# A change to a kernel

A Trainium2 kernel in raw Bass. Each change is traced through the code before it is run; then its result is given, and at the end why.

## The inputs

From the reference program:

~~~python
D_MODEL = 1024
BATCH = 1
SEQ = 1024
DEPTH = 1
DEC_BATCH = 8
DEC_SEQ = 4
PAST_LEN = 512
PAGE_SIZE = 128
CONV_W = D_MODEL // 4
POOL_W = D_MODEL // 4
N_HEADS = 8
HEAD_DIM = (D_MODEL - CONV_W - POOL_W) // N_HEADS
NSA_W = N_HEADS * HEAD_DIM
KV_HEADS = 2
GQA_GROUP = N_HEADS // KV_HEADS
KV_W = KV_HEADS * HEAD_DIM
CONV_WIDTH = 31
CONV_BUF = CONV_WIDTH - 1
POOL_WINDOWS = (2, 4, 8, 16)
POOL_GROUP_W = POOL_W // len(POOL_WINDOWS)
POOL_BUF = max(POOL_WINDOWS) - 1
CMP_STRIDE = 16
CMP_BLOCK = 2 * CMP_STRIDE
SLC_BLOCK = 64
SLC_TOPK = 16
WINDOW = 512
Q_BLOCK = 128
NUM_BUCKETS = 32
MAX_DISTANCE = 128
D_FF = -(-(8 * D_MODEL) // (3 * 256)) * 256
EPS = 1e-6
NEG = -1e30
FORCE = 1e4
OFF_POOL = 2 * CONV_W
OFF_Q = OFF_POOL + POOL_W
OFF_KV = OFF_Q + NSA_W
OFF_GATE = OFF_KV + 6 * KV_W
IN_W = OFF_GATE + 3 * N_HEADS
kernel_name = 'hybrid_conv_pool_nsa_decoder_step'
~~~

The reference program's inputs, by name, type and shape:

~~~text
x_prompt: float32 [1, 1024, 1024]
x_sample: float32 [8, 4, 1024]
cache_cmp_kv: float32 [1, 40, 128, 2, 2, 64]
cache_slc_kv: float32 [1, 40, 128, 2, 2, 64]
cache_win_kv: float32 [1, 8, 512, 2, 2, 64]
state_conv: float32 [1, 8, 30, 256]
state_pool: float32 [1, 8, 15, 256]
page_table: int32 [8, 4]
rel_bias: float32 [32, 8]
norm1: float32 [1, 1024]
w_in: float32 [1, 1024, 2072]
conv_dw: float32 [1, 31, 256]
conv_b: float32 [1, 256]
conv_ln_g: float32 [1, 256]
conv_ln_b: float32 [1, 256]
pool_w: float32 [1, 4, 64, 64]
pool_scale: float32 [1, 256]
cmp_pe_k: float32 [1, 32, 64]
cmp_wk: float32 [1, 32, 64, 64]
cmp_pe_v: float32 [1, 32, 64]
cmp_wv: float32 [1, 32, 64, 64]
w_out: float32 [1, 1024, 1024]
norm2: float32 [1, 1024]
w_gu: float32 [1, 1024, 5632]
w_down: float32 [1, 2816, 1024]
final_norm: float32 [1024]
~~~

## The kernel

This version passes the check below. Parts that the changes do not touch are left out, as marked.

~~~python
import math
from contextlib import ExitStack
import numpy as np
import concourse.bass as bass
from concourse import mybir
F32 = mybir.dt.float32
F32R = mybir.dt.float32r
I32 = mybir.dt.int32
ALU = mybir.AluOpType
ACT = mybir.ActivationFunctionType
AX = mybir.AxisListType.X
P = 128
D = 1024
T = 1024
NB, NS = 8, 4
TS = NB * NS
TT = T + TS
NT = T // P
KD = D // P
PAST, PAGE = 512, 128
NPG = PAST // PAGE
CONV_W, POOL_W, NH, HD, KVH = 256, 256, 8, 64, 2
GQ = NH // KVH
CW, CB = 31, 30
PB = 15
WINS = (2, 4, 8, 16)
STRIDE, CBLK, WINDOW = 16, 32, 512
# ... lines 28 to 34 left out
KVC = 6 * KVH * HD
KVG = KVC + 3 * NH
IN_W = OFF_KV + KVG
NCH = TT // 3
GE, UE = CB + NS, PB + NS
# ... lines 40 to 51 left out
C_GM, C_VA, C_IW, C_FX, C_SEL, C_END = 612, 636, 637, 639, 669, 925
CMPN = 15
KC_L = NB * PAST + TT
KC_N = KC_L // STRIDE - 1
# ... lines 56 to 82 left out
        for G in range(2):
# ... lines 84 to 90 left out
        for br in range(3):
# ... lines 92 to 99 left out
def tile_rows(i):
    return P if i < NT else TS
SJOBS = [(G, br) for G in range(2) for br in range(3)]
# ... lines 103 to 109 left out
GROUPS = [(i, g, br) for i in range(NT) for g in range(KVH) for br in (1, 2, 0)]
# ... lines 111 to 113 left out
def g_width(n):
    i, _, br = GROUPS[n]
# ... lines 116 to 118 left out
def steps():
    for n in range(NG + LAG):
        old = n - LAG
        tiles = g_tiles(old) if old >= 0 else []
        for r in range(GQ):
# ... lines 124 to 133 stand in the diff
            keys += [("kp", j + 2, b) for b in range(4)]
        if j >= 0:
            keys += [("P", j, k) for k in range(len(s_groups(j)))]
# ... lines 137 to 142 left out
UNIT = turn_units()
PUNIT = {k: n for n, k in enumerate([k for k in UNIT if k[0] in "Pt"])}
KUNIT = {k: n for n, k in enumerate([k for k in UNIT if k[0] == "kp"])}
NPT = 3
def build(nc, A, out):
    ctx = ExitStack()
    with ctx:
        def sem(name):
            return ctx.enter_context(nc.semaphore(name))
        def sb(name, shape, at=ctx, dt=F32):
            return at.enter_context(nc.sbuf_tensor(name, shape, dt))
# ... lines 154 to 157 left out
        bank = [t[:, 512 * k:512 * k + 512] for t in (psA, psB, psC, psD) for k in range(2)]
        scores = [psA, psB]
        cpk = sb("cpk", [P, C_END])
        avg = sb("avg", [P, P])
        featT = sb("featT", [P, KD, TT])
        gB = sb("gB", [P, D])
        small = sb("small", [P, 64])
        mhalf, epsc = small[:, 0:1], small[:, 1:2]
        stat, ms, rstd = small[:, 2:11], small[:, 11:20], small[:, 20:29]
        convb, lng, lnb, pscale = (small[:, 29 + 2 * k:31 + 2 * k] for k in range(4))
# ... lines 168 to 173 left out
        mid = ExitStack()
        kvtok = sb("kvtok", [P, NT + 1, KVG], mid)
# ... lines 176 to 179 left out
        btab = sb("btab", [P, NH, 256], mid)
        ctab = sb("ctab", [P, NH, CMPN], mid)
# ... lines 182 to 203 stand in the diff
        sqjunk = pl[:, 1, 0:D]
        dflat = dT[:, :, :].rearrange("p c t -> p (c t)")
        rbias, rbias4 = dflat[0:33, 0:NH], dflat[:, 16:16 + NH]
        fvec = dflat[0:NH, 64:64 + BAND]
        tsel = dflat[:, 448:576]
        distt = dflat[0:33, 576:576 + ND + BAND]
# ... lines 210 to 227 stand in the diff
        sprob = [prob[4], prob[5]]
# ... lines 229 to 235 stand in the diff
        fL = sb("fL", [P, KD, TT], dt=F32R)
        wraw = sb("wraw", [P, 2, KD, P])
# ... lines 238 to 251 left out
        scratch = nc.dram_tensor("bias_scratch", [NH, P, BAND], F32, kind="Internal")
        names = (
# ... lines 254 to 263 stand in the diff
            "y_done y_out0 y_out1").split()
        s = {n: sem(n) for n in names}
        cpage = [sem(f"cmp_page{b}") for b in range(NB)]
# ... lines 267 to 272 stand in the diff
            parts = []
            if at < T:
# ... lines 275 to 297 left out
        def _(sp):
# ... lines 299 to 309 left out
            def load_z(m):
                slot, q = wring[:, m % 3], m - len(ZTILES)
                if m >= 3:
                    sp.wait_ge(s["z_mm"], m - 2)
                if q < 0:
                    sp.dma_start(slot, w_in[:, :, ZTILES[m]:ZTILES[m] + P]).then_inc(s[f"w_in{m % 3}"], 32)
                else:
                    for g in range(KVH):
                        c = OFF_Q + HD * (GQ * g + q)
                        sp.dma_start(slot[:, :, HD * g:HD * g + HD], w_in[:, :, c:c + HD]).then_inc(s[f"w_in{m % 3}"], 16)
            for i in range(2):
                load_x(xring[:, i], i).then_inc(s[f"x_in{i}"], 16)
# ... lines 322 to 324 left out
            sp.dma_start(stin[0:120, 2, :], A["state_pool"][0].rearrange("b t c -> (b t) c")).then_inc(s["state_in"], 16)
# ... lines 326 to 328 left out
            with nc.allow_non_contiguous_dma(reason="per-channel vectors"):
                for t, name in ((convb, "conv_b"), (lng, "conv_ln_g"), (lnb, "conv_ln_b"), (pscale, "pool_scale")):
                    sp.dma_start(t, A[name][0].rearrange("(c p) -> p c", p=P)).then_inc(s["chan_in"], 16)
# ... lines 332 to 339 stand in the diff
            sp.dma_start(kvw[:, :, :], w_in[:, :, OFF_KV:]).then_inc(s["kvw_in"], 16)
            sp.wait_ge(s["pzero"], 1)
            for g in range(4):
                r = slice(HD * (g % 2), HD * (g % 2) + HD)
                sp.dma_start(poolbd[r, g // 2, r], A["pool_w"][0, g]).then_inc(s["poolw_in"], 16)
            sp.dma_start(tri[:, :], A["c_tri"]).then_inc(s["tri_in"], 16)
# ... lines 346 to 389 stand in the diff
            def raw(w, par):
                if not (isinstance(w, int) and w < 2):
                    sp.wait_ge(s["wL_done"], w - 1)
                return wraw[:, par]
            for m in range(KD):
                slot = raw(m, m % 2)
# ... lines 396 to 404 left out
            def load_gu(f, w):
                for x in range(2 * FT):
                    c = (x % 2) * DFF + P * (x // 2)
                    sp.dma_start(raw(w + x, x % 2), w_gu[:, :, bass.ds(f * (FT * P) + c, P)]).then_inc(s[f"raw_in{x % 2}"], 48)
# ... lines 409 to 414 left out
            sp.dma_start(gB[:, :], A["final_norm"][None, :].to_broadcast([P, D])).then_inc(s["gain3_in"], 16)
# ... lines 416 to 418 left out
                dst = out["y_prompt"][0, P * i:P * i + P, :] if i < NT else out["y_sample"].rearrange("b t d -> (b t) d")
                sp.dma_start(dst, yo[i % 2][0:n, :]).then_inc(s[f"y_out{i % 2}"], 16)
# ... lines 421 to 426 stand in the diff
                return pe.transpose(dst, src, ident[0:n, 0:n])
            pe.wait_ge(s["const_in"], 16)
            pe.wait_ge(s["table_in"], 16 * 6)
            pe.wait_ge(s["prep"], 1)
            pe.matmul(bank[0][0:NH, 0:BAND], rbias, distt[:, ND:ND + BAND], start=True, stop=True).then_inc(s["table_mm"], 1)
            for c in range(CMPN):
                at = -(CBLK - 1) - STRIDE * (c - 8) - DLO
                mm = pe.matmul(bank[1][:, NH * c:NH * c + NH], distt[:, at:at + P], rbias, start=True, stop=True)
            mm.then_inc(s["table_mm"], 1)
# ... lines 436 to 442 left out
            for c in range(2):
                mm = turn_tile(bank[7][:, 120 * c:120 * c + 120], stin[0:120, 2, P * c:P * c + P], 120)
# ... lines 445 to 447 left out
            def turn_norm(xs, done, filled, eva, evd):
                for i in range(NT + 1):
# ... lines 450 to 454 left out
                    for k in range(KD):
                        b = bank[2 * (i % 2) + k // 4]
                        mm = turn_tile(b[:, P * (k % 4):P * (k % 4) + n], xs[i % 2][0:n, P * k:P * k + P], n)
# ... lines 458 to 461 left out
            for m in range(NZ):
                pe.wait_ge(s[f"w_in{m % 3}"], 32 * (m // 3 + 1))
                if m >= 2:
                    p = m - 2
                    if p < 4:
                        pe.wait_ge(s["glu_done" if p % 2 else "sig_done"], p // 2 + 1)
                    else:
                        pe.wait_ge(s["zc_done"], p - 3)
                for n, (at, w) in enumerate(chunks):
                    for k in range(KD):
# ... lines 472 to 520 stand in the diff
                assert u == nturn[0]
                nturn[0] += 1
                if u >= 2:
                    pe.wait_ge(s["turn_drain"], u - 1)
                for at, n, srcap in parts:
# ... lines 526 to 554 stand in the diff
            for G in range(2):
                mm = pe.matmul(bank[2 + G][:, 0:24], cpk[0:TS, C_SEL + P * G:C_SEL + P * G + P], kvtok[0:TS, NT, KVC:KVG],
                               start=True, stop=True)
            mm.then_inc(s["gate_mm"], 1)
            pe.wait_ge(s["cmp_ev"], 2)
# ... lines 560 to 562 left out
            pe.wait_ge(s["turn_drain"], nturn[0])
            pe.wait_ge(s["gate_ev"], 1)
            pe.wait_ge(s["qbd_done"], 1)
            def score(j):
                i, br = SJOBS[j]
# ... lines 568 to 570 left out
                if br == 0:
# ... lines 572 to 581 stand in the diff
                            r = slice(32 * (b - 1), 32 * b)
                            pe.matmul(sc[r, 0:PAST], qbd[:, i, r], kpT[kb % 2], start=True, stop=True
                                      ).then_inc(s["keys_used"], 1)
                            mm = pe.matmul(sc[r, PAST:PAST + TS], qbd[:, i, r], knewT[:, br - 1, :], start=True, stop=True)
                mm.then_inc(s["score_mm"], 1)
            def values(j, k):
                i, br = SJOBS[j]
                pu = PUNIT[("P", j, k)]
                pt = probT[pu % NPT]
                o = bank[6 + i]
                pe.wait_ge(s["turn_drain"], UNIT[("P", j, k)] + 1)
                if br == 0:
                    mm = pe.matmul(o[:, 0:P], pt[:, 0:P], vctok[:, 1 + i, :], start=True, stop=True)
                else:
                    for b in range(4):
# ... lines 597 to 605 stand in the diff
                            mm = pe.matmul(ob, pt[0:TS, 32 * b:32 * b + 32], kvtok[0:TS, NT, c:c + P],
                                           start=False, stop=True)
                mm.then_inc(s["probT_used"], 1)
# ... lines 609 to 731 left out
        def _(sc_):
# ... lines 733 to 747 left out
            for m in range(NZ):
# ... lines 749 to 751 left out
                if m == 2:
                    sc_.wait_ge(s["glu_done"], 1)
                for n, (at, w) in enumerate(chunks):
# ... lines 755 to 757 left out
                    elif m < len(ZTILES):
                        for lo, hi, dst in ext_cols(uex, m - 4, at, w, PB, UE, PB):
                            srcap = b[:, lo:hi]
                            if lo:
                                srcap = srcap.rearrange("p (b t) -> p b t", t=NS)
                            op = sc_.copy(dst, srcap)
# ... lines 764 to 799 stand in the diff
                assert u == nturn[0]
                nturn[0] += 1
                sc_.wait_ge(s["turn_fill"], u + 1)
# ... lines 803 to 821 stand in the diff
            def drain_keys(j):
                for b_ in range(4):
# ... lines 824 to 826 left out
                    drain(("kp", j, b_), [(kpT[kb % 2], lambda b: b)])
            def drain_prob(j, k):
                pu = PUNIT[("P", j, k)]
                if pu >= NPT:
                    sc_.wait_ge(s["probT_used"], pu - NPT + 1)
# ... lines 832 to 834 left out
            def expo(j):
                G, br = SJOBS[j]
                sc_.wait_ge(s["score_in"], j + 1)
                if j >= 2:
                    sc_.wait_ge(s["turn_fill"], UNIT[("P", j - 2, len(s_groups(j - 2)) - 1)] + 1)
                sc_.activation(sprob[j % 2][:, 0:s_width(j)], scores[j % 2][:, 0:s_width(j)], ACT.Exp,
                               bias=nmax[:, j % 2:j % 2 + 1], accum_out=sums[G][:, br:br + 1]).then_inc(s["exp_done"], 1)
# ... lines 842 to 869 left out
                    sc_.wait_ge(s["turn_fill"], UNIT[("t", old, len(g_tiles(old)) - 1)] + 1)
# ... lines 871 to 896 left out
            def round_w(w, par, nk):
# ... lines 898 to 900 left out
                sc_.copy(wH[:, par, 0:nk, :], wraw[:, par, 0:nk, :]).then_inc(s["wH_done"], 1)
            def squares(base):
                sc_.wait_ge(s["x_add"], 3 * KD * base)
                for i in range(NT + 1):
# ... lines 905 to 907 left out
                        sc_.wait_ge(s["sq3"], at)
# ... lines 909 to 915 stand in the diff
                    round_w(0, 0, KD)
# ... lines 917 to 961 left out
        def _(dve):
            chain = [0]
            def link(op):
                chain[0] += 1
                op.then_inc(s["dve"], 1)
                dve.wait_ge(s["dve"], chain[0])
# ... lines 968 to 1029 left out
            dve.wait_ge(s["glu_done"], 2)
            dve.wait_ge(s["chan_in"], 96)
            dve.wait_ge(s["pzero"], 1)
            dve.wait_ge(s["turn_x"], NT + 1)
            for k in range(CW):
                for c in range(2):
# ... lines 1036 to 1038 left out
                    else:
                        dve.wait_ge(s["dve"], chain[0] - 1)
                        op = dve.scalar_tensor_tensor(out=y, in0=x, scalar=w, in1=y, op0=ALU.mult, op1=ALU.add)
# ... lines 1042 to 1047 stand in the diff
                    r = slice(HD * hp, HD * hp + HD)
                    S = pl[r, hp, :]
# ... lines 1050 to 1052 left out
                    op = dve.scalar_tensor_tensor(
                        out=dT[r, c, T:TT].rearrange("p (b t) -> p b t", t=NS), in0=smp(S, PB + T, UE, PB, NS),
# ... lines 1055 to 1082 stand in the diff
                    dve.wait_ge(s["late_zero"], 2)
                link(dve.tensor_copy(posk[:, kv:kv + 1], bank[kv][:, KC_N - 1:KC_N]))
                dve.tensor_scalar(dst[:, :], bank[kv][:, 0:KC_N - 1], posk[:, kv:kv + 1], None, ALU.add
                                  ).then_inc(s["cmp_ev"], 1)
# ... lines 1087 to 1248 left out
        def _(pool):
            nst = [0]
            def store(dst, src_):
                nst[0] += 1
                pool.dma_start(dst, src_).then_inc(s["stores"], 16)
# ... lines 1254 to 1285 left out
            op.then_inc(s["newcols_done"], 1)
# ... lines 1287 to 1291 left out
            for c in range(2):
                if c:
                    pool.wait_ge(s["pool_d"], 1)
                u = uex[:, c, :]
# ... lines 1296 to 1323 stand in the diff
                for G in range(2):
                    for b_ in range(4):
                        dst = qbd[gp, G, 32 * b_ + 16 * g:32 * b_ + 16 * g + 16].rearrange("p (r t) -> p r t", t=NS)
# ... lines 1327 to 1338 stand in the diff
        "pool_scale", "cmp_pe_k", "cmp_wk", "cmp_pe_v", "cmp_wv", "w_out", "norm2", "w_gu", "w_down", "final_norm"]
_KVR = KVH * HD * 2
# ... lines 1341 to 1348 left out
def kernel(**inputs):
# ... lines 1350 to 1354 left out
    feed, A = {}, {}
    for n, a in arrays.items():
        feed[f"in_{n}"] = a
        A[n] = nc.dram_tensor(f"in_{n}", a.shape, mybir.dt.from_np(a.dtype), kind="ExternalInput").ap()
# ... lines 1359 to 1362 left out
~~~

## The check

Each version is built for the chip and then run in the instruction-level simulator with its race detector on. The run must end, and the outputs must be finite and agree with the reference within bounds. A version can fail by a data race, a semaphore race, a deadlock, NaN or inf, wrong values, a read of memory that it has not written, or a refusal by the build. The simulator fills memory that was never written with NaN and refuses most reads of bytes that still belong to an earlier tile.

## Change 1, to the kernel above

~~~diff
--- before.py
+++ after.py
@@ -124,10 +124,11 @@
             yield (n, r) if n < NG else None, [(old, x) for x in range(len(tiles)) if x * GQ // len(tiles) == r]
 ZTILES = [CONV_W, 0, CONV_W + P, P, OFF_POOL, OFF_POOL + P]
 NZ = len(ZTILES) + GQ
+EARLY_CP = 3
 def turn_units():
-    keys = [("pe", 0), ("pe", 1), ("knew", 0), ("knew", 1)]
-    keys += [("kT", ty, hf) for ty in range(4) for hf in range(2)]
-    keys += [("cp", b, kv) for b in range(NB) for kv in range(2)]
+    keys = [("cp", b, kv) for b in range(EARLY_CP) for kv in range(2)]
+    keys += [("knew", 0), ("knew", 1)] + [("kT", ty, hf) for ty in range(4) for hf in range(2)]
+    keys += [("pe", 0), ("pe", 1)] + [("cp", b, kv) for b in range(EARLY_CP, NB) for kv in range(2)]
     keys += [("vc", x) for x in range(3)]
     for j in range(-2, NSJ):
         if j + 2 < NSJ and SJOBS[j + 2][1] > 0:
@@ -182,22 +183,24 @@
         stab = sb("stab", [P, 320], mid)
         tri = sb("tri", [P, P], mid)
         convw = sb("convw", [P, 2, CW], mid)
+        posr = sb("posr", [32, 2, P], mid)
+        qbd = sb("qbd", [P, 2, P], mid)
         early = ExitStack()
+        ring = sb("ring", [P, 5 * TT], early)
+        wring = ring[:, 0:3 * D].rearrange("p (s k n) -> p s k n", s=3, k=KD)
+        xring = ring[:, 3 * D:5 * D].rearrange("p (s n) -> p s n", s=2)
+        ysq = ring[:, 0:2 * TT].rearrange("p (c t) -> p c t", c=2)
+        ystd = ring[:, 2 * TT:3 * TT]
+        yc = ring[:, 3 * TT:5 * TT].rearrange("p (c t) -> p c t", c=2)
         kvw = sb("kvw", [P, KD, KVG], early)
-        wring = sb("wring", [P, 3, KD, P], early)
-        xring = sb("xring", [P, 2, D], early)
+        dT = sb("dT", [P, 2, TT], early)
+        poolbd = sb("poolbd", [P, 2, P], early)
         ybuf = sb("ybuf", [P, 2, GLU_L], early)
         glu = sb("glu", [P, 2, GLU_L], early)
         uex = sb("uex", [P, 2, U_L], early)
         pl = sb("pl", [P, 2, U_L], early)
-        dT = sb("dT", [P, 2, TT], early)
-        poolbd = sb("poolbd", [P, 2, P], early)
         stin = sb("stin", [P, 4, 256], early)
         newcols = sb("newcols", [P, 4, TS], early)
-        kflat = kvw[:, :, :].rearrange("p k n -> p (k n)")
-        yc = kflat[:, 0:2 * TT].rearrange("p (c t) -> p c t", c=2)
-        ysq = kflat[:, 2 * TT:4 * TT].rearrange("p (c t) -> p c t", c=2)
-        ystd = kflat[:, 4 * TT:5 * TT]
         yflat = ybuf[:, :, :].rearrange("p c n -> p (c n)")
         xn = [yflat[:, 0:D], yflat[:, D:2 * D]]
         sig = pl[:, 0, 0:TT]
@@ -210,18 +213,19 @@
         lastT = stin[0:32, :, :]
         early.close()
         late = ExitStack()
-        ckT = sb("ckT", [P, KC_L], late)
-        cvT = sb("cvT", [P, KC_L], late)
-        cmpw = sb("cmpw", [P, 2, 8, P], late)
         pages = sb("pages", [P, 8, NPG, 256], late)
         probTb = sb("probTb", [P, NPT, 512], late)
-        qbd = sb("qbd", [P, 2, P], late)
         kcT = sb("kcT", [P, KC_N - 1], late)
         vcT = sb("vcT", [P, KC_N - 1], late)
         vctok = sb("vctok", [P, 3, P], late)
-        posr = sb("posr", [32, 2, P], late)
         probT = [probTb[:, k, :] for k in range(NPT)]
-        late.close()
+        rawkv = ExitStack()
+        cmpw = sb("cmpw", [P, 3, 8, P], rawkv)
+        behind = (5 * TT + KD * KVG + 2 * TT + 2 * P) - (8 * NPG * 256 + NPT * 512 + 2 * (KC_N - 1) + 3 * P + 24 * P)
+        sb("gap", [P, behind], rawkv)
+        ckT = sb("ckT", [P, KC_L], rawkv)
+        cvT = sb("cvT", [P, KC_L], rawkv)
+        rawkv.close()
         late2 = ExitStack()
         probs = sb("probs", [P, SLOTS, T], late2)
         prob = [probs[:, k, :] for k in range(SLOTS)]
@@ -229,7 +233,11 @@
         kpT = [prob[6][:, 512 * k:512 * k + 512] for k in range(2)]
         osmp = [prob[7][:, P * k:P * k + P] for k in range(2)]
         gjunk = prob[7][:, 256:304]
+        def page_slot(pj, b):
+            return pages[:, 4 * pj + b] if pj < 2 else \
+                prob[8 * (pj - 2) + b].rearrange("p (n c) -> p n c", n=NPG)
         late2.close()
+        late.close()
         mid.close()
         xt = sb("xt", [P, NT + 1, D])
         fH = sb("fH", [P, KD, TT], dt=F32R)
@@ -254,10 +262,10 @@
             "const_in table_in gain_in x_in0 x_in1 state_in w_in0 w_in1 w_in2 kvw_in ptab_in chan_in poolw_in "
             "tri_in table_mm table_ev fvec_ev fvec_out btab_in tsel_done prep "
             "sq_done ms_done rstd_done xn_done turn_x evac_xa evac_xd state_turn state_ev "
-            "z_mm sig_done glu_done zc_done kv_mm kv_ev gates_done valid_done "
+            "z_mm sig_done glu_done zc_done kv_mm kv_ev gates_done valid_done last_out "
             "dve pool pairsum pool_used pool_d conv_done mean_mm yc_done sq2_done var_mm std_done inv_done norm_done "
             "mix_done pool_mm newcols_done last_turn last_ev stores pzero "
-            "late_zero turn_fill turn_drain page_in0 page_in1 cmpw_in0 cmpw_in1 cmpw_used cmp_mm pos_done cmp_ev posr_in "
+            "late_zero turn_fill turn_drain page_in0 page_in1 page_in2 page_in3 cmpw_in0 cmpw_in1 cmpw_in2 cmpw_used cmp_mm pos_done cmp_ev posr_in "
             "gate_mm gate_ev qbd_done score_mm score_in exp_done probT_used keys_used out_done rec_done scaled o_ev "
             "x2_in mixH_done mixL_done raw_in0 raw_in1 wH_done wL_done unit_mm back_ev back_turn x_add "
             "sq3 ms3 rstd3 xn3 turn3 evac3a evac3d silu_done hid_done aH_done aL_done y_add gain2_in gain3_in "
@@ -267,6 +275,7 @@
         block = ctx.enter_context(nc.Block())
         chunks = [(NCH * n, NCH) for n in range(3)]
         lnchunks = [(0, 512), (512, 512), (T, TS)]
+        POOL_BANKS = ((0, 1, 2), (3, 6, 7))
         def smp(t, L, ext, lo, n):
             return t[:, L:].rearrange("p (b g) -> p b g", g=ext)[:, :, lo:lo + n]
         def ext_cols(t, c, at, w, start, ext, lo):
@@ -332,8 +341,6 @@
                 for c in range(2):
                     sp.dma_start(convw[:, c, :], A["conv_dw"][0].rearrange("k (c p) -> c p k", p=P)[c]
                                  ).then_inc(s["chan_in"], 16)
-            page = [[sp.value_load(A["page_table"][b:b + 1, n:n + 1], min_val=0, max_val=NPHYS - 1)
-                     for n in range(NPG)] for b in range(NB)]
             for i in range(2, NT + 1):
                 sp.wait_ge(s["xn_done"], i - 1)
                 load_x(xring[:, i % 2], i).then_inc(s[f"x_in{i % 2}"], 16)
@@ -346,44 +353,58 @@
             sp.wait_ge(s["fvec_out"], 16)
             band = bass.AP(tensor=scratch, offset=P - 1, ap=[[BAND - 1, P], [P * BAND, NH], [1, 2 * P]])
             sp.dma_start(btab[:, :, :], band).then_inc(s["btab_in"], 16)
-            for m in range(3, NZ):
-                load_z(m)
-            sp.wait_ge(s["mix_done"], 4)
-            sp.wait_ge(s["stores"], 16 * STORES_E)
             sp.dma_start(posr[:, 0, 0:HD], A["cmp_pe_k"][0]).then_inc(s["posr_in"], 16)
             sp.dma_start(posr[:, 0, HD:P], A["cmp_pe_k"][0]).then_inc(s["posr_in"], 16)
             sp.dma_start(posr[:, 1, 0:HD], A["cmp_pe_v"][0]).then_inc(s["posr_in"], 16)
             sp.dma_start(posr[:, 1, HD:P], A["cmp_pe_v"][0]).then_inc(s["posr_in"], 16)
+            page = []
+            for m in range(3, NZ):
+                load_z(m)
+                for b in range(len(page), min(NB, 2 * (m - 2))):
+                    page.append([sp.value_load(A["page_table"][b:b + 1, n:n + 1], min_val=0, max_val=NPHYS - 1)
+                                 for n in range(NPG)])
             for b in range(NB):
+                if b == 0:
+                    sp.wait_ge(s["norm_done"], 2)
+                elif b == 3:
+                    sp.wait_ge(s["mix_done"], 2)
+                    sp.wait_ge(s["kv_mm"], NT + 1)
                 for n in range(NPG):
                     sp.dma_start(pages[:, b, n, :], A["cache_cmp_kv"][0].rearrange("f p a g d -> f p (a g d)")[
                         bass.ds(page[b][n], 1), :, :].rearrange("f p n -> (f p) n")).then_inc(cpage[b], 16)
             sp.wait_ge(s["late_zero"], 2)
-            for q in range(8):
+            def load_cmpw(q):
                 kv, l0 = q // 4, 8 * (q % 4)
-                if q >= 2:
-                    sp.wait_ge(s["cmpw_used"], q - 1)
+                if q >= 3:
+                    sp.wait_ge(s["cmpw_used"], q - 2)
                 w = A["cmp_wv" if kv else "cmp_wk"][0, l0:l0 + 8].rearrange("l d e -> d l e")
                 for g in range(KVH):
                     r = slice(HD * g, HD * g + HD)
-                    sp.dma_start(cmpw[r, q % 2, :, r], w).then_inc(s[f"cmpw_in{q % 2}"], 16)
-            for pj in range(4):
+                    sp.dma_start(cmpw[r, q % 3, :, r], w).then_inc(s[f"cmpw_in{q % 3}"], 16)
+            def load_pages(pj):
                 G, br = pj // 2, 1 + pj % 2
-                if pj < 2:
-                    sp.wait_ge(s["turn_fill"], UNIT[("cp", 4 * pj + 3, 1)] + 1)
-                else:
-                    sp.wait_ge(s["probT_used"], PUNIT[("P", br, 0)] + 1)
+                if pj == 2:
+                    sp.wait_ge(s["cmpw_used"], 8)
                 for b in range(4):
-                    slot = pages[:, 4 * (pj % 2) + b]
+                    slot = page_slot(pj, b)
+                    if pj < 2:
+                        sp.wait_ge(s["turn_fill"], UNIT[("cp", 4 * pj + b, 1)] + 1)
                     if br == 1:
                         for n in range(NPG):
                             sp.dma_start(slot[:, n, :], A["cache_slc_kv"][0].rearrange("f p a g d -> f p (a g d)")[
-                                bass.ds(page[4 * G + b][n], 1), :, :].rearrange("f p n -> (f p) n")).then_inc(s["page_in0"], 16)
+                                bass.ds(page[4 * G + b][n], 1), :, :].rearrange("f p n -> (f p) n")).then_inc(s[f"page_in{pj}"], 16)
                     else:
                         sp.dma_start(slot[:, :, :], A["cache_win_kv"][0, 4 * G + b].rearrange(
-                            "(n p) a g d -> p n (a g d)", p=PAGE)).then_inc(s["page_in1"], 16)
+                            "(n p) a g d -> p n (a g d)", p=PAGE)).then_inc(s[f"page_in{pj}"], 16)
+            for q in range(3):
+                load_cmpw(q)
+            load_pages(0)
+            for q in range(3, 8):
+                load_cmpw(q)
+            for pj in range(1, 4):
+                load_pages(pj)
             sp.wait_ge(s["o_ev"], NT)
-            sp.wait_ge(s["stores"], 16 * STORES_M)
+            sp.wait_ge(s["stores"], 16 * STORES)
             for i in range(NT + 1):
                 load_x(xt[:, i, :], i).then_inc(s["x2_in"], 16)
             sp.dma_start(gB[:, :], A["norm2"].to_broadcast([P, D])).then_inc(s["gain2_in"], 16)
@@ -421,6 +442,7 @@
             sp.wait_ge(s["y_out0"], 16 * (NT // 2 + 1))
             sp.wait_ge(s["y_out1"], 16 * (NT // 2))
             sp.wait_ge(s["stores"], 16 * STORES)
+            sp.wait_ge(s["last_out"], 16 * LASTS)
         @block.tensor
         def _(pe):
             def turn_tile(dst, src, n):
@@ -472,49 +494,16 @@
                         mm = pe.matmul(bank[3 * (m % 2) + n][:, 0:w], wring[:, m % 3, k, :], featT[:, k, at:at + w],
                                        start=(k == 0), stop=(k == KD - 1))
                 mm.then_inc(s["z_mm"], 1)
-            pe.wait_ge(s["kvw_in"], 16)
-            pe.wait_ge(s["zc_done"], NZ - 4)
-            hk = KVG // 2
-            for i in range(NT + 1):
-                n = tile_rows(i)
-                if i >= 3:
-                    pe.wait_ge(s["kv_ev"], i - 2)
-                for hf in range(2):
-                    for k in range(KD):
-                        mm = pe.matmul(bank[2 * (i % 3) + hf][0:n, 0:hk], featT[:, k, P * i:P * i + n],
-                                       kvw[:, k, hk * hf:hk * hf + hk], start=(k == 0), stop=(k == KD - 1))
-                mm.then_inc(s["kv_mm"], 1)
-            pe.wait_ge(s["state_ev"], 2)
-            pe.wait_ge(s["newcols_done"], 1)
-            for c in range(2):
-                turn_tile(bank[6][0:30, P * c:P * c + P], glu[:, c, T:CB + T], P)
-                turn_tile(bank[6][0:15, 256 + P * c:256 + P * c + P], uex[:, c, T:PB + T], P)
-            for c in range(2):
-                turn_tile(bank[7][0:TS, P * c:P * c + P], newcols[:, c, :], P)
-                mm = turn_tile(bank[7][0:TS, 256 + P * c:256 + P * c + P], newcols[:, 2 + c, :], P)
-            mm.then_inc(s["last_turn"], 1)
-            pe.wait_ge(s["kv_ev"], NT + 1)
-            pe.wait_ge(s["conv_done"], 1)
-            for n, (at, w) in enumerate(lnchunks):
-                for c in range(2):
-                    y = ybuf[:, c, at:at + w] if at < T else smp(ybuf[:, c, :], CB + T, GE, 0, NS)
-                    mm = pe.matmul(bank[n][:, 0:w], avg[:, :], y, start=(c == 0), stop=(c == 1))
-            mm.then_inc(s["mean_mm"], 1)
-            pe.wait_ge(s["sq2_done"], 1)
-            for n, (at, w) in enumerate(lnchunks):
-                for c in range(2):
-                    mm = pe.matmul(bank[3 + n][:, 0:w], avg[:, :], ysq[:, c, at:at + w], start=(c == 0), stop=(c == 1))
-            mm.then_inc(s["var_mm"], 1)
-            pe.wait_ge(s["poolw_in"], 64)
-            pe.wait_ge(s["pool_d"], 2)
-            for c in range(2):
-                if c == 0:
-                    pe.wait_ge(s["yc_done"], 1)
-                else:
-                    pe.wait_ge(s["std_done"], 1)
-                for n, (at, w) in enumerate(chunks):
-                    mm = pe.matmul(bank[3 * c + n][:, 0:w], poolbd[:, c, :], dT[:, c, at:at + w], start=True, stop=True)
-                mm.then_inc(s["pool_mm"], 1)
+                if m == 7:
+                    pe.wait_ge(s["state_ev"], 2)
+                    pe.wait_ge(s["newcols_done"], 1)
+                    for c in range(2):
+                        turn_tile(bank[6][0:30, P * c:P * c + P], glu[:, c, T:CB + T], P)
+                        turn_tile(bank[6][0:15, 256 + P * c:256 + P * c + P], uex[:, c, T:PB + T], P)
+                    for c in range(2):
+                        turn_tile(bank[7][0:TS, P * c:P * c + P], newcols[:, c, :], P)
+                        mm = turn_tile(bank[7][0:TS, 256 + P * c:256 + P * c + P], newcols[:, 2 + c, :], P)
+                    mm.then_inc(s["last_turn"], 1)
             nturn = [0]
             def turn(key, parts, first=None):
                 u = UNIT[key]
@@ -526,29 +515,65 @@
                     m = srcap.free_size()
                     mm = turn_tile(bank[4 + u % 2][0:m, at:at + n], srcap, n)
                 mm.then_inc(s["turn_fill"], 1)
-            pe.wait_ge(s["last_ev"], 1)
-            pe.wait_ge(s["mix_done"], 4)
-            pe.wait_ge(s["posr_in"], 64)
-            for kv in range(2):
-                turn(("pe", kv), [(0, 32, posr[:, kv, :])])
+            pe.wait_ge(s["kvw_in"], 16)
+            pe.wait_ge(s["zc_done"], NZ - 4)
+            hk = KVG // 2
+            def channel_mean(src, done):
+                for n, (at, w) in enumerate(lnchunks):
+                    for c in range(2):
+                        mm = pe.matmul(bank[4 + n][:, 0:w], avg[:, :], src(c, at, w), start=(c == 0), stop=(c == 1))
+                mm.then_inc(s[done], 1)
+            def turn_pages(b):
+                pe.wait_ge(cpage[b], 16 * NPG)
+                for kv in range(2):
+                    turn(("cp", b, kv), [(P * x, P, pages[:, b, x, P * kv:P * kv + P]) for x in range(NPG)])
+            for i in range(NT + 1):
+                n = tile_rows(i)
+                if i >= 2:
+                    pe.wait_ge(s["kv_ev"], i - 1)
+                for hf in range(2):
+                    for k in range(KD):
+                        mm = pe.matmul(bank[2 * (i % 2) + hf][0:n, 0:hk], featT[:, k, P * i:P * i + n],
+                                       kvw[:, k, hk * hf:hk * hf + hk], start=(k == 0), stop=(k == KD - 1))
+                mm.then_inc(s["kv_mm"], 1)
+                if i == 1:
+                    pe.wait_ge(s["last_ev"], 1)
+                    pe.wait_ge(s["conv_done"], 1)
+                    channel_mean(lambda c, at, w: ybuf[:, c, at:at + w] if at < T else
+                                 smp(ybuf[:, c, :], CB + T, GE, 0, NS), "mean_mm")
+                elif i == 2:
+                    pe.wait_ge(s["sq2_done"], 1)
+                    channel_mean(lambda c, at, w: ysq[:, c, at:at + w], "var_mm")
+                elif i == NT - EARLY_CP:
+                    pe.wait_ge(s["std_done"], 1)
+                if NT - EARLY_CP <= i < NT:
+                    turn_pages(i - (NT - EARLY_CP))
+            pe.wait_ge(s["poolw_in"], 64)
+            pe.wait_ge(s["pool_d"], 2)
+            pe.wait_ge(s["kv_ev"], NT + 1)
+            for c in range(2):
+                for n, (at, w) in enumerate(chunks):
+                    mm = pe.matmul(bank[POOL_BANKS[c][n]][:, 0:w], poolbd[:, c, :], dT[:, c, at:at + w], start=True, stop=True)
+                mm.then_inc(s["pool_mm"], 1)
             for w in range(2):
                 turn(("knew", w), [(0, TS, kvtok[0:TS, NT, 256 * (w + 1):256 * (w + 1) + P])])
             for ty in range(4):
                 col = (0, 128, 256, 512)[ty]
                 for hf in range(2):
                     turn(("kT", ty, hf), [(P * x, P, kvtok[:, 4 * hf + x, col:col + P]) for x in range(4)])
-            for b in range(NB):
-                pe.wait_ge(cpage[b], 16 * NPG)
-                for kv in range(2):
-                    turn(("cp", b, kv), [(P * x, P, pages[:, b, x, P * kv:P * kv + P]) for x in range(NPG)])
+            pe.wait_ge(s["posr_in"], 64)
+            for kv in range(2):
+                turn(("pe", kv), [(0, 32, posr[:, kv, :])])
+            for b in range(EARLY_CP, NB):
+                turn_pages(b)
             pe.wait_ge(s["turn_drain"], nturn[0])
             for kv in range(2):
                 srcT = cvT if kv else ckT
                 for l in range(CBLK):
                     q = 4 * kv + l // 8
                     if l % 8 == 0:
-                        pe.wait_ge(s[f"cmpw_in{q % 2}"], 32 * (q // 2 + 1))
-                    mm = pe.matmul(bank[kv][:, 0:KC_N], cmpw[:, q % 2, l % 8, :],
+                        pe.wait_ge(s[f"cmpw_in{q % 3}"], 32 * (q // 3 + 1))
+                    mm = pe.matmul(bank[kv][:, 0:KC_N], cmpw[:, q % 3, l % 8, :],
                                    srcT[:, l:l + STRIDE * (KC_N - 1) + 1:STRIDE], start=(l == 0), stop=(l == CBLK - 1))
                     if l % 8 == 7:
                         mm.then_inc(s["cmpw_used"], 1)
@@ -572,10 +597,10 @@
                     mm = pe.matmul(sc[:, 0:P], qbd[:, i, :], kcT[:, P * i:P * i + P], start=True, stop=True)
                 else:
                     pj = 2 * i + br - 1
-                    pe.wait_ge(s[f"page_in{br - 1}"], (i + 1) * (256 if br == 1 else 64))
+                    pe.wait_ge(s[f"page_in{pj}"], 256 if br == 1 else 64)
                     for b in range(5):
                         if b < 4:
-                            turn(("kp", j, b), [(P * x, P, pages[:, 4 * (pj % 2) + b, x, 0:P]) for x in range(NPG)])
+                            turn(("kp", j, b), [(P * x, P, page_slot(pj, b)[:, x, 0:P]) for x in range(NPG)])
                         if b >= 1:
                             kb = KUNIT[("kp", j, b - 1)]
                             pe.wait_ge(s["turn_drain"], UNIT[("kp", j, b - 1)] + 1)
@@ -597,9 +622,9 @@
                         r = slice(32 * b, 32 * b + 32)
                         ob = o[r, P * br:P * br + P]
                         if k == 0:
-                            slot = 4 * ((2 * i + br - 1) % 2) + b
+                            slot = page_slot(2 * i + br - 1, b)
                             for x in range(NPG):
-                                mm = pe.matmul(ob, pt[:, P * x + 32 * b:P * x + 32 * b + 32], pages[:, slot, x, P:2 * P],
+                                mm = pe.matmul(ob, pt[:, P * x + 32 * b:P * x + 32 * b + 32], slot[:, x, P:2 * P],
                                                start=(x == 0), stop=False)
                         else:
                             c = 256 * br + P
@@ -764,36 +789,13 @@
                     else:
                         op = sc_.mul(qT[:, m - len(ZTILES), at:at + w], b[:, 0:w], HD ** -0.5)
                 op.then_inc(s["sig_done" if m in (0, 2) else "zc_done"], 1)
+                if m == 8:
+                    sc_.wait_ge(s["last_turn"], 1)
+                    sc_.wait_ge(s["state_turn"], 1)
+                    sc_.copy(lastT[0:30, 0, :], bank[6][0:30, 0:256])
+                    sc_.copy(lastT[0:15, 1, :], bank[6][0:15, 256:512])
+                    sc_.copy(lastT[:, 2:4, :], bank[7][0:TS, :].rearrange("p (k n) -> p k n", k=2)).then_inc(s["last_ev"], 1)
             hk = KVG // 2
-            for i in range(NT + 1):
-                n = tile_rows(i)
-                sc_.wait_ge(s["kv_mm"], i + 1)
-                for hf in range(2):
-                    op = sc_.copy(kvtok[0:n, i, hk * hf:hk * hf + hk], bank[2 * (i % 3) + hf][0:n, 0:hk])
-                op.then_inc(s["kv_ev"], 1)
-            sc_.wait_ge(s["kv_ev"], NT + 1)
-            sc_.activation(kvtok[:, 0:NT, KVC:KVG], kvtok[:, 0:NT, KVC:KVG], ACT.Sigmoid).then_inc(s["gates_done"], 1)
-            sc_.activation(kvtok[0:TS, NT, KVC:KVG], kvtok[0:TS, NT, KVC:KVG], ACT.Sigmoid).then_inc(s["gates_done"], 1)
-            sc_.wait_ge(s["yc_done"], 1)
-            for c in range(2):
-                op = sc_.activation(ysq[:, c, :], yc[:, c, :], ACT.Square)
-            op.then_inc(s["sq2_done"], 1)
-            sc_.wait_ge(s["var_mm"], 1)
-            sc_.wait_ge(s["prep"], 1)
-            for n, (at, w) in enumerate(lnchunks):
-                op = sc_.activation(ystd[:, at:at + w], bank[3 + n][:, 0:w], ACT.Sqrt, bias=epsc)
-            op.then_inc(s["std_done"], 1)
-            sc_.wait_ge(s["norm_done"], 2)
-            sc_.wait_ge(s["chan_in"], 96)
-            for c in range(2):
-                sc_.activation(featT[:, c, :], yc[:, c, :], ACT.Silu, bias=lnb[:, c:c + 1], scale=lng[:, c:c + 1]
-                               ).then_inc(s["mix_done"], 1)
-            for c in range(2):
-                sc_.wait_ge(s["pool_mm"], c + 1)
-                for n, (at, w) in enumerate(chunks):
-                    op = sc_.activation(featT[:, 2 + c, at:at + w], bank[3 * c + n][:, 0:w], ACT.Copy,
-                                        scale=pscale[:, c:c + 1])
-                op.then_inc(s["mix_done"], 1)
             nturn = [0]
             def drain(key, copies):
                 u = UNIT[key]
@@ -803,19 +805,57 @@
                 for dst, srcfn in copies:
                     op = sc_.copy(dst, srcfn(bank[4 + u % 2]))
                 op.then_inc(s["turn_drain"], 1)
-            sc_.wait_ge(s["mix_done"], 4)
-            sc_.wait_ge(s["stores"], 16 * STORES_E)
-            for kv in range(2):
-                drain(("pe", kv), [((cvT if kv else ckT)[:, KC_L - 32:KC_L], lambda b: b[:, 0:32])])
+            def drain_pages(b_):
+                for kv in range(2):
+                    drain(("cp", b_, kv), [((cvT if kv else ckT)[:, PAST * b_:PAST * b_ + PAST], lambda b: b)])
+            for i in range(NT + 1):
+                n = tile_rows(i)
+                sc_.wait_ge(s["kv_mm"], i + 1)
+                for hf in range(2):
+                    op = sc_.copy(kvtok[0:n, i, hk * hf:hk * hf + hk], bank[2 * (i % 2) + hf][0:n, 0:hk])
+                op.then_inc(s["kv_ev"], 1)
+                if i == 1:
+                    sc_.wait_ge(s["yc_done"], 1)
+                    for c in range(2):
+                        op = sc_.activation(ysq[:, c, :], yc[:, c, :], ACT.Square)
+                    op.then_inc(s["sq2_done"], 1)
+                elif i == 2:
+                    sc_.wait_ge(s["var_mm"], 1)
+                    sc_.wait_ge(s["prep"], 1)
+                    for k, (at, w) in enumerate(lnchunks):
+                        op = sc_.activation(ystd[:, at:at + w], bank[4 + k][:, 0:w], ACT.Sqrt, bias=epsc)
+                    op.then_inc(s["std_done"], 1)
+                elif i == NT - EARLY_CP:
+                    sc_.wait_ge(s["yc_done"], 1)
+                    sc_.wait_ge(s["newcols_done"], 1)
+                    sc_.wait_ge(s["pool_d"], 2)
+                    sc_.wait_ge(s["last_out"], 16 * LASTS)
+                if NT - EARLY_CP <= i < NT:
+                    drain_pages(i - (NT - EARLY_CP))
+            sc_.wait_ge(s["kv_ev"], NT + 1)
+            sc_.wait_ge(s["norm_done"], 2)
+            sc_.wait_ge(s["chan_in"], 96)
+            for c in range(2):
+                sc_.activation(featT[:, c, :], yc[:, c, :], ACT.Silu, bias=lnb[:, c:c + 1], scale=lng[:, c:c + 1]
+                               ).then_inc(s["mix_done"], 1)
+            for c in range(2):
+                sc_.wait_ge(s["pool_mm"], c + 1)
+                for n, (at, w) in enumerate(chunks):
+                    op = sc_.activation(featT[:, 2 + c, at:at + w], bank[POOL_BANKS[c][n]][:, 0:w], ACT.Copy,
+                                        scale=pscale[:, c:c + 1])
+                op.then_inc(s["mix_done"], 1)
+            sc_.activation(kvtok[:, 0:NT, KVC:KVG], kvtok[:, 0:NT, KVC:KVG], ACT.Sigmoid).then_inc(s["gates_done"], 1)
+            sc_.activation(kvtok[0:TS, NT, KVC:KVG], kvtok[0:TS, NT, KVC:KVG], ACT.Sigmoid).then_inc(s["gates_done"], 1)
             for w in range(2):
                 drain(("knew", w), [(knewT[:, w, :], lambda b: b[:, 0:TS])])
             for ty in range(4):
                 for hf in range(2):
                     dst = (ckT[:, NB * PAST:], cvT[:, NB * PAST:], kslcT, kwinT)[ty]
                     drain(("kT", ty, hf), [(dst[:, 512 * hf:512 * hf + 512], lambda b: b)])
-            for b_ in range(NB):
-                for kv in range(2):
-                    drain(("cp", b_, kv), [((cvT if kv else ckT)[:, PAST * b_:PAST * b_ + PAST], lambda b: b)])
+            for kv in range(2):
+                drain(("pe", kv), [((cvT if kv else ckT)[:, KC_L - 32:KC_L], lambda b: b[:, 0:32])])
+            for b_ in range(EARLY_CP, NB):
+                drain_pages(b_)
             drain(("vc", 0), [(vctok[0:NCMP, 0, :], lambda b: b[0:NCMP, 0:P])])
             for G in range(2):
                 drain(("vc", 1 + G), [(vctok[:, 1 + G, :], lambda b: b[:, 0:P])])
@@ -909,7 +949,7 @@
                     sc_.activation(sqb2[base - 1][0:n, :], xt[0:n, i, :], ACT.Square, accum_out=stat[0:n, i:i + 1]
                                    ).then_inc(s["sq3"], 1)
             sqb2 = [aH_sq, sqb]
-            sc_.wait_ge(s["stores"], 16 * STORES_M)
+            sc_.wait_ge(s["stores"], 16 * STORES)
             for k in range(KD):
                 sc_.copy(fH[:, k, :], featT[:, k, :]).then_inc(s["mixH_done"], 1)
                 if k == 0:
@@ -1042,6 +1082,20 @@
                     chain[0] += 1
                     op.then_inc(s["dve"], 1)
             dve.wait_ge(s["dve"], chain[0])
+            dve.engine_nop().then_inc(s["conv_done"], 1)
+            dve.wait_ge(s["mean_mm"], 1)
+            for n, (at, w) in enumerate(lnchunks):
+                for c in range(2):
+                    y, b, o = ybuf[:, c, at:at + w], bank[4 + n][:, 0:w], yc[:, c, at:at + w]
+                    if at == T:
+                        y = smp(ybuf[:, c, :], CB + T, GE, 0, NS)
+                        b, o = (v.rearrange("p (b t) -> p b t", t=NS) for v in (b, o))
+                    op = dve.tensor_tensor(o, y, b, ALU.subtract)
+            op.then_inc(s["yc_done"], 1)
+            dve.wait_ge(s["std_done"], 1)
+            link(dve.reciprocal(ystd, ystd))
+            for c in range(2):
+                dve.tensor_tensor(yc[:, c, :], yc[:, c, :], ystd, ALU.mult).then_inc(s["norm_done"], 1)
             for c in range(2):
                 dve.wait_ge(s["pairsum"], c + 1)
                 for hp in range(2):
@@ -1055,28 +1109,9 @@
                         scalar=cpk[r, C_IW + c:C_IW + c + 1], in1=smp(uex[r, c, :], PB + T, UE, PB, NS),
                         op0=ALU.mult, op1=ALU.subtract)
                 op.then_inc(s["pool_d"], 1)
-            dve.engine_nop().then_inc(s["conv_done"], 1)
-            dve.wait_ge(s["last_turn"], 1)
-            dve.wait_ge(s["state_turn"], 1)
-            dve.tensor_copy(lastT[0:30, 0, :], bank[6][0:30, 0:256])
-            dve.tensor_copy(lastT[0:15, 1, :], bank[6][0:15, 256:512])
-            dve.tensor_copy(lastT[:, 2:4, :], bank[7][0:TS, :].rearrange("p (k n) -> p k n", k=2)).then_inc(s["last_ev"], 1)
             dve.wait_ge(s["gates_done"], 1)
             dve.tensor_scalar(kvtok[:, 0, KVC:KVC + NH], kvtok[:, 0, KVC:KVC + NH], cpk[:, C_VA:C_VA + 1], None, ALU.mult
                               ).then_inc(s["valid_done"], 1)
-            dve.wait_ge(s["mean_mm"], 1)
-            for n, (at, w) in enumerate(lnchunks):
-                for c in range(2):
-                    y, b, o = ybuf[:, c, at:at + w], bank[n][:, 0:w], yc[:, c, at:at + w]
-                    if at == T:
-                        y = smp(ybuf[:, c, :], CB + T, GE, 0, NS)
-                        b, o = (v.rearrange("p (b t) -> p b t", t=NS) for v in (b, o))
-                    op = dve.tensor_tensor(o, y, b, ALU.subtract)
-            op.then_inc(s["yc_done"], 1)
-            dve.wait_ge(s["std_done"], 1)
-            link(dve.reciprocal(ystd, ystd))
-            for c in range(2):
-                dve.tensor_tensor(yc[:, c, :], yc[:, c, :], ystd, ALU.mult).then_inc(s["norm_done"], 1)
             for kv, dst in ((0, kcT), (1, vcT)):
                 dve.wait_ge(s["cmpw_used"], 4 * (kv + 1))
                 if kv == 0:
@@ -1296,28 +1331,22 @@
                 plink(pool.tensor_tensor(a[:, 1:], u[:, 1:], u[:, :-1], ALU.add))
                 if c == 0:
                     pool.tensor_tensor(b[hi, 3:], a[hi, 3:], a[hi, 1:-2], ALU.add).then_inc(s["pairsum"], 1)
+                    pool.wait_ge(s["last_ev"], 1)
+                    pool.dma_start(out["new_conv_prompt"], lastT[0:CB, 0, :]).then_inc(s["last_out"], 16)
+                    pool.dma_start(out["new_pool_prompt"], lastT[0:PB, 1, :]).then_inc(s["last_out"], 16)
+                    for b_ in range(NB):
+                        r = slice(NS * b_, NS * b_ + NS)
+                        pool.dma_start(out["new_conv_sample"][b_, CB - NS:], lastT[r, 2, :]).then_inc(s["last_out"], 16)
+                        pool.dma_start(out["new_pool_sample"][b_, PB - NS:], lastT[r, 3, :]).then_inc(s["last_out"], 16)
                 else:
                     plink(pool.tensor_tensor(b[:, 3:], a[:, 3:], a[:, 1:-2], ALU.add))
                     plink(pool.tensor_tensor(a[:, 7:], b[:, 7:], b[:, 3:-4], ALU.add))
                     pool.tensor_tensor(b[hi, 15:], a[hi, 15:], a[hi, 7:-8], ALU.add).then_inc(s["pairsum"], 1)
-            pool.wait_ge(s["kv_ev"], NT + 1)
-            for br, name in ((0, "cmp"), (1, "slc")):
-                store(out[f"new_{name}_prompt"].rearrange("(i p) n -> p i n", p=P), kvtok[:, 0:NT, 256 * br:256 * br + 256])
-                store(out[f"new_{name}_sample"], kvtok[0:TS, NT, 256 * br:256 * br + 256])
-            store(out["new_win_prompt"].rearrange("(i p) n -> p i n", p=P), kvtok[:, NT - WINDOW // P:NT, 512:768])
-            for b_ in range(NB):
-                store(out["new_win_sample"][b_, WINDOW - NS:], kvtok[NS * b_:NS * b_ + NS, NT, 512:768])
-            pool.wait_ge(s["last_ev"], 1)
-            store(out["new_conv_prompt"], lastT[0:CB, 0, :])
-            store(out["new_pool_prompt"], lastT[0:PB, 1, :])
-            for b_ in range(NB):
-                store(out["new_conv_sample"][b_, CB - NS:], lastT[NS * b_:NS * b_ + NS, 2, :])
-                store(out["new_pool_sample"][b_, PB - NS:], lastT[NS * b_:NS * b_ + NS, 3, :])
-            assert nst[0] == STORES == STORES_M == STORES_E
-            pool.wait_ge(s["mix_done"], 4)
-            pool.wait_ge(s["stores"], 16 * STORES_E)
+            pool.wait_ge(s["pairsum"], 2)
+            pool.memset(qbd[:, :, :], 0.0).then_inc(s["late_zero"], 1)
+            pool.wait_ge(s["kv_mm"], NT + 1)
+            pool.wait_ge(s["pool_mm"], 2)
             pool.memset(cmpw[:, :, :, :], 0.0).then_inc(s["late_zero"], 1)
-            pool.memset(qbd[:, :, :], 0.0).then_inc(s["late_zero"], 1)
             pool.wait_ge(s["late_zero"], 2)
             for g in range(KVH):
                 gp = slice(HD * g, HD * g + HD)
@@ -1327,12 +1356,21 @@
                         at = T + 16 * G + NS * b_
                         op = pool.tensor_copy(dst, qT[gp, :, at:at + NS])
             op.then_inc(s["qbd_done"], 1)
+            pool.wait_ge(s["kv_ev"], NT + 1)
+            for br, name in ((0, "cmp"), (1, "slc")):
+                store(out[f"new_{name}_prompt"].rearrange("(i p) n -> p i n", p=P), kvtok[:, 0:NT, 256 * br:256 * br + 256])
+                store(out[f"new_{name}_sample"], kvtok[0:TS, NT, 256 * br:256 * br + 256])
+            store(out["new_win_prompt"].rearrange("(i p) n -> p i n", p=P), kvtok[:, NT - WINDOW // P:NT, 512:768])
+            for b_ in range(NB):
+                store(out["new_win_sample"][b_, WINDOW - NS:], kvtok[NS * b_:NS * b_ + NS, NT, 512:768])
+            assert nst[0] == STORES
             rstds("ms3", "rstd3", 0)
             pool.wait_ge(s["mixL_done"], KD)
             pool.wait_ge(s["sq3"], NT + 1)
             pool.memset(yT[:, :, :], 0.0).then_inc(s["y_add"], 1)
             rstds("ms3", "rstd3", NT + 1)
-STORES_E = STORES_M = STORES = 3 + 4 + 1 + NB + 2 + 2 * NB
+STORES = 3 + 4 + 1 + NB
+LASTS = 2 + 2 * NB
 NPHYS = 40
 _INS = ["x_prompt", "x_sample", "cache_cmp_kv", "cache_slc_kv", "cache_win_kv", "state_conv", "state_pool",
         "page_table", "rel_bias", "norm1", "w_in", "conv_dw", "conv_b", "conv_ln_g", "conv_ln_b", "pool_w",
~~~

### Trace

1. Hunks in order.
   - `turn_units`: cp for b 0..2 first, then knew, kT, pe, cp 3..7.
   - Allocation: `posr` and `qbd` move to `mid`. `ring` (5*TT) carries wring, xring, ysq, ystd and yc. `dT` and `poolbd` sit before `ybuf`. `rawkv` holds a 3-slot cmpw, a gap, ckT and cvT. `probs` now lies above `vctok`, and `page_slot` puts pj 2 and 3 in prob slots.
   - Semaphores: last_out, page_in2, page_in3 and cmpw_in2 are added. `POOL_BANKS` is new.
   - SP: posr load is earlier, page registers are read inside the load_z loop, and page and cmpw loads are restaged.
   - PE: last turns at m == 7, LN matmuls in banks 4..6 inside the kv loop, cp turns at i 5..7, kv banks 0..3.
   - ACT mirrors this and takes the lastT copies. DVE runs LN before the pool differences. Pool issues `last_out` DMAs early, moves its memsets, and stores later. STORES splits off LASTS.

2. Addresses, in fp32 columns from the end of `mid`. TT=1056, KVG=768+24=792, KC_L=4096+1056=5152, KC_N=321.
   - Early: ring 0..5280, kvw ..11616, dT ..13728, poolbd ..13984. With GLU_L=30+1024+272=1326, ybuf ends at 16636 and glu, which starts at 16640, at 19292. With U_L=15+1024+152=1191, uex ends at 21678 and pl at 24062. stin ends at 25088, newcols at 25216.
   - Late: pages 0..8192, probTb ..9728, kcT and vcT ..10368, vctok ..10752, cmpw ..13824. `behind` is 13984-13824=160, positive. ckT is 13984..19136 and cvT 19136..24288.
   - ckT thus starts exactly at ybuf. The early region grew by 160 columns and `mid` by 512, about 2.6 KiB; the full total cannot be formed from the printed lines.

3. Does `ring` clash with itself? yc (3168..5280) lies on xring. DVE passed `turn_x` NT+1 before the convolution, so x has been consumed. ysq (0..2112) and ystd (2112..3168) lie on wring. ACT writes ysq after `yc_done`, which follows `mean_mm`, and PE issues that after the whole z loop; matmuls complete in program order. The last wring read is over.

4. Page DMAs over `ring`. Slots 0..2 cover 0..3072: ysq and most of ystd. SP waits `norm_done` 2, after the last ystd read, and var_mm precedes std_done. Slots 3..7 cover 3072..8192: the ystd tail, yc and kvw. They wait `mix_done` 2 (both Silu reads of yc) and `kv_mm` 9. Both are covered.

5. Do early drains overwrite live data? cp 0..2 write ckT columns 0..1536, addresses 13984..15520 (ybuf), and cvT columns 0..1536, 19136..20672 (the end of glu and part of uex). ACT at i == 5 waits `yc_done` (ybuf readers PE and DVE), `newcols_done`, `pool_d` 2 (DVE reads of uex and, through pairsum, Pool's) and `last_out` 288. The last one implies last_ev, so the PE transposes of glu and uex are over. kT and pe drains later reach pl and stin columns 0..223; pool_d 2 and last_out cover those. poolbd and dT, needed until pool_mm, end at 13984 and stay clear.

6. cmpw is 10752..13824, over kvw, dT and part of poolbd. The memset waits `kv_mm` 9 and `pool_mm` 2. SP loads follow `late_zero` 2. Three slots: q=3 waits cmpw_used 1, q=7 waits 5. PE waits 32*(q//3+1): q=0 gives 32, q=3 gives 64, q=7 on slot 1 gives 96. A slot's next DMA follows PE's wait and use, so increments of two loads do not mix.

7. PSUM.
   - m=9 uses banks 3..5, m=8 banks 0..2, and `zc_done` 6 frees them.
   - At m=7 banks 6 and 7 are written after `state_ev` 2. ACT copies them and gives last_ev; PE waits last_ev before the mean in 4, 5, 6.
   - var_mm rewrites 4..6 after sq2_done, which follows yc_done, DVE's last bank read.
   - kv tile i uses banks 2*(i%2), +1. i=2 waits kv_ev 1, i=5 waits 4, i=8 waits 7.
   - Turns begin in bank 4 after std_done.
   - Pool matmuls take 0,1,2 and 3,6,7 after kv_ev 9.
   - Compression in banks 0, 1 waits the full turn_drain, whose last drains follow ACT's pool evacuation. The Trainium skill makes same-bank access by two engines an error, and every bank handover here has a wait.

8. Is there a cycle? ACT at m=8 waits last_turn, which PE issues after m=7; that needs newcols_done and state_ev. PE m=8 needs zc_done 3 and m=9 needs 4, and m=5 data reaches Pool without any later ACT step. The producers of state_ev and the waits before newcols are left out; both were prerequisites of Pool's work before. PE i=1 waits last_ev and conv_done. ACT i=1 evacuates, then waits yc_done. PE i=2 needs kv_ev 1 and then sq2_done. ACT i=2 has kv_mm 3 before var_mm. PE i=5 waits std_done, then cpage[0], which needs SP's norm_done 2: DVE gives it without ACT beyond std_done. ACT i=5 waits pool_d 2 and last_out. Pool's c=0 waits last_ev (met), c=1 waits pool_d 1, which DVE gives after LN. No cycle.

9. Unit numbers. PE: cp 0..5, knew 6,7, kT 8..15, pe 16,17, cp 3..7 at 18..27. ACT drains in the same order. At u=2 PE waits turn_drain 1, which ACT gives after i=5's waits. PE then needs kv_ev 6 for i=7, already met. The asserts hold.

10. SP tail. Registers: m=3 gives 2 rows, m=4 gives 4, m=6 gives 8, so all 8 exist before the cp loads. load_pages(0) waits turn_fill of cp b, whose pages were issued before. cmpw 0..2 are loaded earlier, and compression frees slots for q=3. pj=0: 16 DMAs give 256; window gives 64; each pj has its own semaphore. last_out is 18*16 and `nst` is 3+4+1+8, if the three unseen stores are unchanged.

11. pj 2 and 3 in prob slots. With base 10752, slots 0..3 are 10752..14848 and slots 8..11 are 18944..23040. They lie on cmpw, ckT and cvT; `cmpw_used` 8 is all compression reads. sprob, kpT and osmp are slots 4..7, disjoint. SLOTS is left out; at least 12 is needed, and old probs at 0 with pages at 12352 fit 12. Could prompt probabilities overwrite page data? Their source is PE scores; the sample values precede them if PE's order is sample then prompt, but those lines are left out. PE's in-order matmuls would close it.

12. Moved work. Silu writes featT 0,1 after kv_ev 9, so kv matmuls have read it. Sigmoid waits that too, and precedes the knew drains in ACT order, so PE's gate matmul after the full turn_drain sees it. qbd copies follow zc_done through kv_mm. posr is fresh in `mid` and fully loaded by four DMAs. ACT reads PSUM into SBUF for lastT, legal, after state_turn. Removing ACT's `stores` wait leaves stin protected by last_out; the three early stores are not printed, but lastT already overwrites stin without waiting for them.

13. Weighing. No printed line yields a fault. The riskiest new access is the early cp drain into ybuf, glu and uex, closed by the four waits at `i == NT - EARLY_CP`. The residual risk is in unseen lines: prob slot reuse by the prompt phase, SLOTS, and the producers of newcols. The forecast is a pass.

Verdict before the run: it passes the check (chance of passing: 77 in 100).

### Result

The version passed the check.

## Why change 1 passed

A near version failed with a semaphore race:

~~~text
SemaphoreRace: PE (I-1949) waits for semaphore $163 page_in1 >= 64, which can be met by SP (I-739) (incremented it to 16), SP (I-741) (incremented it to 32), SP (I-743) (incremented it to 48), SP (I-745) (incremented it to 64) and also by SP (I-763) (incremented it to 80), SP (I-764) (incremented it to 96), SP (I-765) (incremented it to 112), SP (I-766) (incremented it to 128): on hardware the wait may pass after either.
~~~

From that version to this one:

~~~diff
--- before.py
+++ after.py
@@ -266,5 +266,5 @@
             "dve pool pairsum pool_used pool_d conv_done mean_mm yc_done sq2_done var_mm std_done inv_done norm_done "
             "mix_done pool_mm newcols_done last_turn last_ev stores pzero "
-            "late_zero turn_fill turn_drain page_in0 page_in1 cmpw_in0 cmpw_in1 cmpw_in2 cmpw_used cmp_mm pos_done cmp_ev posr_in "
+            "late_zero turn_fill turn_drain page_in0 page_in1 page_in2 page_in3 cmpw_in0 cmpw_in1 cmpw_in2 cmpw_used cmp_mm pos_done cmp_ev posr_in "
             "gate_mm gate_ev qbd_done score_mm score_in exp_done probT_used keys_used out_done rec_done scaled o_ev "
             "x2_in mixH_done mixL_done raw_in0 raw_in1 wH_done wL_done unit_mm back_ev back_turn x_add "
@@ -393,8 +393,8 @@
                         for n in range(NPG):
                             sp.dma_start(slot[:, n, :], A["cache_slc_kv"][0].rearrange("f p a g d -> f p (a g d)")[
-                                bass.ds(page[4 * G + b][n], 1), :, :].rearrange("f p n -> (f p) n")).then_inc(s["page_in0"], 16)
+                                bass.ds(page[4 * G + b][n], 1), :, :].rearrange("f p n -> (f p) n")).then_inc(s[f"page_in{pj}"], 16)
                     else:
                         sp.dma_start(slot[:, :, :], A["cache_win_kv"][0, 4 * G + b].rearrange(
-                            "(n p) a g d -> p n (a g d)", p=PAGE)).then_inc(s["page_in1"], 16)
+                            "(n p) a g d -> p n (a g d)", p=PAGE)).then_inc(s[f"page_in{pj}"], 16)
             for q in range(3):
                 load_cmpw(q)
@@ -598,5 +598,5 @@
                 else:
                     pj = 2 * i + br - 1
-                    pe.wait_ge(s[f"page_in{br - 1}"], (i + 1) * (256 if br == 1 else 64))
+                    pe.wait_ge(s[f"page_in{pj}"], 256 if br == 1 else 64)
                     for b in range(5):
                         if b < 4:
~~~

The change removes SP's wait `sp.wait_ge(s["probT_used"], PUNIT[("P", br, 0)] + 1)` before the third and fourth page loads. It puts them in `prob` slots, behind only `sp.wait_ge(s["cmpw_used"], 8)`. In the passing kernel that removed wait came after PE had used the first group's pages, so PE had already passed its `page_in` wait.

The near version dropped the wait but kept two shared semaphores. `page_in1` took four window DMAs for `pj` 1 (16 to 64) and four more for `pj` 3 (80 to 128). PE's wait for 64 could be met by either set, as the message says. Nothing orders the later set after that wait, since `cmpw_used` 8 comes before all scoring, or after the four increments that the wait counts. `page_in0` was shared by `pj` 0 and 2; the message does not name it.

This version has `then_inc(s[f"page_in{pj}"], 16)` and `pe.wait_ge(s[f"page_in{pj}"], 256 if br == 1 else 64)`. Each wait equals all the increments its semaphore ever gets: 16 DMAs give 256, four give 64. The rule comes from the message. The Trainium skill's DMA page supports it: with two DMAs in flight on one semaphore, the later one's early completions can fill the count. On a chip (not run), PE could then read pages that have not landed.

The trace in hindsight. The forecast was right. Step 10 holds the decisive fact, "each pj has its own semaphore", with 256 and 64 correctly counted. It does not say that the removed `probT_used` wait had made sharing safe, so the main semaphore risk was noted but not argued. Step 6 did argue it for the three `cmpw_in` semaphores.

Step 3 is loose in one place: `wring` ends at column 3072, so the last 96 columns of `ystd` (2112..3168) lie on `xring`, which its `turn_x` argument also covers. The recounted addresses (13984, 19136, 24288, 10752), `behind` = 160, units 0 to 27 and 16*18 = 288 agree with the code.

Step 11 rests on left-out lines for `SLOTS` and the prompt phase's reuse of the slots, step 8 for `state_ev` and the work before `newcols_done`, and step 10 for three early stores. The pass settles these for the checker only.

To carry over. When a change moves DMA loads to fresh buffers and drops the wait that held them back, check whether the removed wait also kept a shared completion semaphore's later increments behind the consumer's earlier wait. If it did, and nothing else orders those increments after that wait or after the increments it counts, give each load in flight its own semaphore, let the wait take all the increments in flight, or hold the later load behind the earlier wait again.
